# A change to a kernel

A Trainium2 kernel in raw Bass. Each change is traced through the code before it is run; then its result is given, and at the end why.

## The inputs

From the reference program:

~~~python
D_MODEL = 1024
BATCH = 1
SEQ = 256
DEPTH = 2
CONV_CH = D_MODEL // 2
CONV_WIDTH = 31
SB_HEADS = 8
SB_HEAD_DIM = 64
SB_WIDTH = SB_HEADS * SB_HEAD_DIM
Q_BLOCK = 128
EV_IN = 2 * CONV_CH + 3 * SB_WIDTH
EV_OUT_IN = CONV_CH + SB_WIDTH
LRU_WIDTH = D_MODEL
LRU_BLOCKS = 8
LRU_BLOCK_SIZE = LRU_WIDTH // LRU_BLOCKS
LRU_CONV_WIDTH = 4
LRU_C = 8.0
N_GROUPS = 4
EXPERTS_PER_GROUP = 4
N_EXPERTS = N_GROUPS * EXPERTS_PER_GROUP
TOP_K = 2
GROUP_SCORE_K = 2
D_FF_EXPERT = 512
MOE_BLOCK = 128
N_EVEN = (DEPTH + 1) // 2
N_ODD = DEPTH // 2
EPS = 1e-6
GRID_W = 64
CTX_LEN = 256
HEAD_DIM = 64
BLOCK = 128
WINDOW = 128
A_HEADS = 4
A_KV_HEADS = 2
B_HEADS = 4
B_KV_HEADS = 2
C_HEADS = 8
C_Q_RANK = 256
C_KV_RANK = 128
C_NOPE_DIM = 64
C_ROPE_DIM = 32
C_V_DIM = 64
D_MIX = (A_HEADS + B_HEADS) * HEAD_DIM + C_HEADS * C_V_DIM
D_FF = 4 * D_MODEL
ROPE_THETA = 10000.0
NORM_EPS = 1e-6
NEG_INF = -1e30
DEEPNORM_ALPHA = (2 * DEPTH) ** 0.25
DEEPNORM_BETA = (8 * DEPTH) ** -0.25
def setup_inputs(seed=0):
    out = dict(first_inputs(seed))
    for name, value in second_inputs(seed + 1).items():
        if name != "x":
            out[name + "_2"] = value
    return out
def setup_inputs(seed=0):
    import zlib
    import numpy as np
    out = dict(_drawn_inputs(seed))
    spreads = {}
    factors = {'ev_dw_b': 3.266,
     'ev_ln_g': 3.429,
     'ev_ln_b': 5.492,
     'ev_q_g': 2.865,
     'ev_k_g': 4.342,
     'od_conv_b': 2.675,
     'od_rg_b': 8.0,
     'od_ig_b': 4.665,
     'ctx_2': 6.501,
     'c_ctx_2': 2.748,
     'b_mod_2': 7.107,
     'sink_a_2': 64.0,
     'q_norm_b_2': 8.0,
     'k_norm_b_2': 8.0,
     'mla_q_norm_2': 8.0,
     'mla_kv_norm_2': 8.0,
     'w_uq_2': 5.377,
     'w_uk_2': 5.838}
    for name, (base, spread) in spreads.items():
        noise = np.random.default_rng([zlib.crc32(name.encode()), seed]).standard_normal(out[name].shape)
        drawn = base * np.exp(spread * noise) if base else spread * noise
        out[name] = __import__('jax').numpy.asarray(drawn.astype(out[name].dtype))
    for name, factor in factors.items():
        out[name] = (out[name] * factor).astype(out[name].dtype)
    return out
~~~

## The kernel

This version passes the check below. Parts that the changes do not touch are left out, as marked.

~~~python
import math
from contextlib import ExitStack
import numpy as np
import concourse.bass as bass
# ... lines 5 to 11 stand in the diff
ALPHA = 4.0 ** 0.25
PARAMS = [
    ("c", 8), ("c2", 8), ("cc2", 8), ("mod_b0", 48), ("mod_b1", 48), ("b_mod0", 48), ("b_mod1", 48),
    ("mixg0", 8), ("mixg1", 8), ("ffng0", 8), ("ffng1", 8), ("dww", 124), ("dwb", 4), ("lng", 4), ("lnb", 4),
    ("evq", 1), ("evk", 1), ("odw", 32), ("odb", 8), ("rgb", 8), ("igb", 8), ("lam", 8),
    ("qn0", 1), ("qn1", 1), ("kn0", 1), ("kn1", 1), ("mq0", 2), ("mq1", 2), ("mkv0", 1), ("mkv1", 1),
    ("l1g0", 8), ("l1g1", 8), ("l1b0", 8), ("l1b1", 8), ("l2g0", 8), ("l2g1", 8), ("l2b0", 8), ("l2b1", 8),
# ... lines 19 to 80 left out
class Tok:
    def __init__(self, sem, val):
        self.sem, self.val = sem, val
class Queue:
    def __init__(self, sem):
        self.sem, self.n, self.q, self.last, self.pending = sem, 0, [], None, []
    def __call__(self, fn, *after, sig=True):
        self.q.append((self.pending + list(after), fn, sig))
        self.pending = []
        if sig:
            self.n += 1
            self.last = Tok(self.sem, self.n)
            return self.last
    def emit(self, eng):
        self.regs = None
        self.run(eng, self.q, {})
    def run(self, eng, items, seen):
        def wait(after):
            for t in after:
                if t is None:
                    continue
                if isinstance(t, (list, tuple)):
                    wait(t)
                elif seen.get(t.sem.name, 0) < t.val:
                    eng.wait_ge(t.sem, t.val)
                    seen[t.sem.name] = t.val
        for item in items:
# ... lines 108 to 118 stand in the diff
            else:
                after, fn, sig = item
                wait(after)
                ins = fn(eng)
                if sig:
                    ins.then_inc(self.sem, 1)
class Load:
# ... lines 126 to 133 stand in the diff
class Turn:
    def __init__(self, slots):
        self.slots, self.i = slots, -1
    def take(self):
        self.i = (self.i + 1) % len(self.slots)
        return self.slots[self.i]
def build(nc, d):
    F32 = mybir.dt.float32
    ALU = mybir.AluOpType
    ACT = mybir.ActivationFunctionType
    AX = mybir.AxisListType
# ... lines 145 to 155 stand in the diff
        cnt = ctx.enter_context(nc.sbuf_tensor("cnt", [P, 16], mybir.dt.int32))
# ... lines 157 to 169 stand in the diff
        G = Queue(ctx.enter_context(nc.semaphore("s_pool")))
        XX = XXt[:, :].rearrange("p (k n) -> p k n", k=8)
        HH = HHt[:, :].rearrange("p (k n) -> p k n", k=8)
        def par_(name, i=0, n=1, rows=slice(0, P)):
            o, w = POFF[name]
            return par[rows, o + i:o + i + n]
        def con_(name, rows=slice(0, P), a=0, b=None):
            o, w = COFF[name]
            return con[rows, o + a:o + (w if b is None else b)]
        def tt(E, out, a, b, op, *after):
            return E(lambda e: e.tensor_tensor(out, a, b, op), *after)
        def ts(E, out, a, s1, s2, op0, op1, *after):
            if s2 is None:
                return E(lambda e: e.tensor_scalar(out, a, s1, None, op0), *after)
            return E(lambda e: e.tensor_scalar(out, a, s1, s2, op0, op1), *after)
        def stt(out, a, s, b, op0, op1, *after):
            return V(lambda e: e.scalar_tensor_tensor(out=out, in0=a, scalar=s, in1=b, op0=op0, op1=op1), *after)
        def cp(E, out, a, *after):
            return E(lambda e: e.tensor_copy(out, a), *after)
        def act(out, a, f, *after, scale=1.0, bias=0.0, accum=None):
            if accum is None:
                return A(lambda e: e.activation(out, a, f, bias=bias, scale=scale), *after)
            return A(lambda e: e.activation(out, a, f, bias=bias, scale=scale, accum_out=accum), *after)
        def mm(out, l, r, start, stop, *after, sig=False, skip=False):
            return T(lambda e: e.matmul(out, l, r, start=start, stop=stop, skip_group_check=skip), *after, sig=sig)
        def mms(out, pairs, *after):
            for i, (l, r) in enumerate(pairs):
                t = mm(out, l, r, i == 0, i == len(pairs) - 1, *(after if i == 0 else ()), sig=i == len(pairs) - 1)
            return t
        def tp(out, a, *after, sig=False):
            n = a.shape[0]
            return T(lambda e: e.transpose(out, a, con_("ident", slice(0, n), 0, n)), *after, sig=sig)
        def vrecip(out, a, *after):
            return V(lambda e: e.reciprocal(out, a), *after)
        def join():
            qs = (T, V, A, G)
            ends = [q.last for q in qs]
            for q in qs:
                q.pending = [t for t in ends if t is not None]
        def bc(ap, n):
            return ap.unsqueeze(1).broadcast_to([ap.shape[0], n, ap.shape[1]])
        class Chunk:
            def __init__(self, i):
                self.slot, self.released = i % NSLOT, None
                self.ready = Tok(slot_sem[self.slot], 16 * (i // NSLOT + 1))
# ... lines 215 to 227 stand in the diff
            for q in qs:
# ... lines 229 to 240 stand in the diff
                n = len(conds)
                self.acc, self.banks = [Slot(a) for a in acc], banks
                self.mod = modt[out][:, 0:48 * n].rearrange("p (j n) -> p j n", n=n)
                self.ends = []
                self.gen = self.parts(which, l, conds, parts, bias)
            def step(self, n=1):
                for _ in range(n):
                    next(self.gen, None)
            def end(self):
                for _ in self.gen:
                    pass
                return self.mod, self.ends
            def parts(self, which, l, conds, parts, bias):
                acc = self.acc
                for g in range(3):
                    on = [i for i in range(len(conds)) if g < parts[i]]
                    nxt = chunk(which, l, 0, g)
                    yield
                    for k in range(8):
                        ck = nxt
                        if k < 7:
                            nxt = chunk(which, l, k + 1, g)
# ... lines 263 to 285 left out
        loads = [(par[:, :], d["par"]), (con[:, :], d["con"]), (XX[:, :, 0:256], d["xT"])]
# ... lines 287 to 295 left out
        def rms_mod(x, gname, mod, s0, t_mod, t_x):
# ... lines 297 to 303 left out
            ends = []
# ... lines 305 to 310 left out
        def moe(l, mod, t_h, which, ml, conds, parts, bias, out):
            w = [MW]
            def wk(n):
                w[0] += n
                return work[:, w[0] - n:w[0]]
            bR = bank[0]
            rw = par_("rw", 0, 128).rearrange("p (k e) -> p k e", k=8)
            for t2 in range(2):
                t = mms(bR[:, 16 * t2:16 * t2 + 16], [(H1[:, k, P * t2:P * t2 + P], rw[:, k, :]) for k in range(8)], t_h)
            sc, bi, top, sel, gate, mask, pq = [wk(32) for _ in range(7)]
            c1, c2 = wk(128), wk(128)
            gs, gsel, den, rden = wk(8), wk(8), wk(2), wk(2)
# ... lines 323 to 325 left out
            def rank_below(out, v, n, lim, t):
                a = v.unsqueeze(2).broadcast_to([P, n, 4, 4])
                b = v.unsqueeze(3).broadcast_to([P, n, 4, 4])
# ... lines 329 to 331 left out
                tb = tt(V, x2, x2, lt.unsqueeze(1).broadcast_to([P, n, 4, 4]), MUL, tb)
                tb = tt(V, x1, x1, x2, ADD, ta, tb)
                tb = V(lambda e: e.tensor_reduce(out, x1, AX.X, ADD), tb)
                return ts(V, out, out, float(lim), None, ALU.is_lt, None, tb)
            t_s = act(sc, bR[:, 0:32], ACT.Sigmoid, t)
            t_b = tt(V, bi.rearrange("p (a e) -> p a e", a=2), sc.rearrange("p (a e) -> p a e", a=2), bc(par_("rb", 0, 16), 2), ADD, t_s)
            t_t = rank_below(g4(top), g4(bi), 8, 2, t_b)
            t = tt(V, sel, bi, top, MUL, t_t)
            t = V(lambda e: e.tensor_reduce(gs, g4(sel), AX.X, ADD), t)
            t_g = rank_below(g4(gsel), g4(gs), 2, 1, t)
# ... lines 342 to 348 stand in the diff
            bP = bank[1]
            mm(bP[:, 0:16], con_("strict"), mask[:, 0:16], True, True, t_m)
# ... lines 351 to 357 stand in the diff
            Y = [bank[4 + i // 2][:, 256 * (i % 2):256 * (i % 2) + 256] for i in range(8)]
            bs = Turn([Slot(bank[i]) for i in range(4)])
            for s in bs.slots:
                s.free = [t_s, t_pq, t_n]
            t_rows = []
            for a in range(2):
                for h in range(2):
                    b = bs.take()
                    for k in range(4):
                        t = tp(b.t[:, P * k:P * k + P], H1[:, 4 * h + k, P * a:P * a + P], b.free, t_h, sig=k == 3)
                    o_ = rows[:, a, 512 * h:512 * h + 512]
                    t_rows.append(act(o_, b.t[:, :], ACT.Copy, t) if h else cp(V, o_, b.t[:, :], t))
                    b.free = [t_rows[-1]]
            t_z = [V(lambda e, i=i: e.memset(bank[4 + i][:, :], 0.0)) for i in range(4)]
# ... lines 372 to 383 stand in the diff
                for a in range(2):
                    i = 16 * a + e
                    tg = ts(V, g.t[:, a, :], io, pq[:, i:i + 1], gate[:, i:i + 1], ALU.is_equal, MUL, t_pq, t_gate, g.free)
                for a in range(2):
                    i = 16 * a + e
                    t = ts(V, p.t[:, a, :], io, pq[:, i:i + 1], None, ALU.is_equal, None, p.free)
                return t, tg
            def spread(g, dst, tg):
                b = bs.take()
                for a in range(2):
                    t = tp(b.t[:, P * a:P * a + P], g.t[:, a, :], b.free, tg, sig=a == 1)
                g.free = [t]
# ... lines 396 to 402 stand in the diff
                    for k in range(4):
# ... lines 404 to 498 stand in the diff
            return ends, nxt
        def even(mod, t_h):
            w = [MW]
            def wk(n):
                w[0] += n
                return work[:, w[0] - n:w[0]]
            up = wk(4 * 286).rearrange("p (c n) -> p c n", c=4)
            cv = wk(1024).rearrange("p (c n) -> p c n", c=4)
            qT = wk(1024).rearrange("p (c n) -> p c n", c=4)
            kT = wk(1024).rearrange("p (c n) -> p c n", c=4)
            vt = wk(1024).rearrange("p (c n) -> p c n", c=2)
            sg = wk(1024).rearrange("p (c n) -> p c n", c=4)
            t0 = V(lambda e: e.memset(up[:, :, 0:30], 0.0))
            bs = Turn([Slot(b) for b in bank[0:7]])
            val = []
            t_u = []
            for j in range(2):
                ck = chunk("evin", j)
                b = bs.take()
                for m in range(2):
                    t = mms(b.t[:, 256 * m:256 * m + 256], [(ck.view(8)[:, k, P * m:P * m + P], H1[:, k, :]) for k in range(8)],
                            ck.ready, b.free, t_h)
                ck.released = t
# ... lines 522 to 559 left out
            for n, (dst, gain) in enumerate(((qT, gq), (kT, par_("evk")))):
                for j in range(2):
# ... lines 562 to 568 left out
                    pv = b.t[:, :].rearrange("p (m n) -> p m n", m=2)
# ... lines 570 to 603 left out
            st = con_("strict")
            two = lambda ap: ap.rearrange("p (a n) -> p a n", n=128)[:, 0:3:2, :]
            S_, B_ = {}, {}
            o_end = [None]
            pair = {}
            for i in range(10):
# ... lines 610 to 641 left out
                if i >= 2:
                    h = i - 2
                    c, r = h // 2, slice(64 * (h % 2), 64 * (h % 2) + 64)
                    x, tx = B_[h]
# ... lines 646 to 671 left out
        def project_out(name, src, mod, t_src):
            ends = []
            bs = Turn([Slot(b) for b in bank[0:7]])
            for j in range(4):
# ... lines 676 to 681 left out
                for m in range(2):
                    o_ = 2 * j + m
# ... lines 684 to 687 left out
        def odd(mod, t_h):
            w = [MW]
            def wk(n):
                w[0] += n
                return work[:, w[0] - n:w[0]]
# ... lines 693 to 697 left out
            th = wk(2048).rearrange("p (c n) -> p c n", c=8)
# ... lines 699 to 715 left out
            t0 = V(lambda e: e.memset(xp[:, :, 0:3], 0.0))
            bs = Turn([Slot(b) for b in bank[0:7]])
            t_x, t_y = {}, []
            def half(j):
# ... lines 720 to 725 left out
                pv = b.t[:, :].rearrange("p (m n) -> p m n", m=2)
# ... lines 727 to 764 left out
            ends = []
# ... lines 766 to 769 left out
        def mix2(l, mod, t_mod, t_x):
            last = l == 1
            w = [0]
            def wk(n):
                w[0] += n
                return work[:, w[0] - n:w[0]]
# ... lines 776 to 784 left out
            sq, t1, t2_ = wk(1024), wk(512), wk(512)
            s1 = m1t[:, 0:16].rearrange("p (k n) -> p k n", n=2)
            t = ts(V, s1, mod[:, 8:16, :], 1.0, None, ADD, None, t_mod)
            t_h = []
# ... lines 789 to 793 left out
            def proj(ck, cols, n, off=0, rows=None):
                b = bs.take()
                wv = ck.view(8)
                dst = (b.t[:, 0:n] if rows is None else b.t[rows, 0:n])
# ... lines 798 to 819 left out
            def values(ck, cols, dst):
                b = bs.take()
                wv = ck.view(8)
# ... lines 823 to 889 left out
            R = slice(64, 96)
# ... lines 891 to 903 left out
            wv = ck.t[:, 0:1536].rearrange("p (k n) -> p k n", k=2)
# ... lines 905 to 912 left out
            for h in range(0, 8, 2):
                b = bs.take()
                pv = b.t[R, :].rearrange("p (h n) -> p h n", h=2)
# ... lines 916 to 951 left out
            st = Turn([Slot(small[:, 16 + 4 * i:20 + 4 * i]) for i in range(5)])
# ... lines 953 to 960 left out
            SM, PT = {}, {}
            cur = [None]
            t_o = []
            for i in range(N + 3):
                if i < N:
# ... lines 966 to 982 left out
                    nm, den, rd = s4.t[:, 0:1], s4.t[:, 1:2], s4.t[:, 2:3]
                    p = pr.take()
                    if h < 4:
# ... lines 986 to 996 left out
                        te = cp(V, s.t[:, n:n + 1], par_(f"sink{l}", h), fr)
# ... lines 998 to 1009 left out
                if 2 <= i <= N + 1:
                    p, t, nk = SM[i - 2]
                    b = tb_.take()
                    for j in range(nk):
                        tl = tp(b.t[:, P * j:P * j + P], p.t[:, P * j:P * j + P], t, b.free, sig=j == nk - 1)
# ... lines 1015 to 1022 left out
                if i >= 3:
# ... lines 1024 to 1040 left out
                    tl = mms(o.t[64 * r:64 * r + 64, 0:128], [(vv(kt0 + j), x.t[:, P * j:P * j + P]) for j in range(nk)], t, dv, o.free)
# ... lines 1042 to 1047 left out
        def ln_res(n, sc, gname, bname, l, t_x):
            tmp = work[:, 0:4096].rearrange("p (k n) -> p k n", k=8)
# ... lines 1050 to 1064 left out
            ends = []
# ... lines 1066 to 1068 left out
            return ends
        def gated(dst, src, mod, j, n, ends, t, tmp_slot):
            s = tmp_slot.take()
            ta = []
            for q in range(n // 256):
                c = slice(256 * q, 256 * q + 256)
                ta.append(act(s.t[:, c], src[:, c], ACT.Copy, t, s.free, scale=mod[:, j, q:q + 1]))
            tv = stt(dst[:, 0:n], dst[:, 0:n], ALPHA, s.t[:, 0:n], MUL, ADD, ta)
            s.free = [tv]
            ends.append(tv)
            return ta
        def layer2(l, t_x, mod, t_mod, bg):
            last = l == 1
            n = 256 if last else 512
            t_o = mix2(l, mod, t_mod, t_x)
            join()
            bs = Turn([Slot(b) for b in bank])
            tmp = Turn([Slot(work[:, 512 * i:512 * i + 512]) for i in range(2)])
            ends = []
            for j in range(4):
                ck = chunk("wout", l, j)
                for m in range(2):
                    b = bs.take()
# ... lines 1092 to 1151 stand in the diff
        t_o = even(mod, t_h)
        join()
        t_x = project_out("evout", O1, mod, t_o)
        t_h = rms_mod(X1, "ffng0", mod, 24, t_mod, t_x)
        join()
        t_x, (mod, t_mod) = moe(0, mod, t_h, "mod", 1, cond1, [3], "mod_b1", 1)
        join()
        t_h = rms_mod(X1, "mixg1", mod, 0, t_mod, t_x)
        join()
        t_o = odd(mod, t_h)
        join()
        t_x = project_out("odout", O1, mod, t_o)
        t_h = rms_mod(X1, "ffng1", mod, 24, t_mod, t_x)
        join()
        t_x, (mod, t_mod) = moe(1, mod, t_h, "mod2", 0, cond2, [3, 3], "b_mod0", 0)
        ctx_after, ctx_at = T.last, len(chunks)
        join()
        bg = Modulation("mod2", 1, cond2, [3, 1], "b_mod1", 1, wacc, Turn([Slot(bank[7])]))
        t_x = layer2(0, [t_x, t_ctx], mod, t_mod, bg)
        mod, t_mod = bg.end()
        t_x = layer2(1, t_x, mod, t_mod, bg)
        assert len(plan) == NCHUNK
        block = ctx.enter_context(nc.Block())
        @block.sync
        def _(sp):
            for dst, src in loads:
                sp.dma_start(dst, src).then_inc(s_in, 16)
            for i, ck in enumerate(chunks):
                if i == ctx_at:
                    sp.wait_ge(ctx_after.sem, ctx_after.val)
                    sp.dma_start(XX[:, :, 256:512], d["cT"]).then_inc(s_ctx, 16)
                if i >= NSLOT:
                    r = chunks[i - NSLOT].released
                    sp.wait_ge(r.sem, r.val)
                sp.dma_start(ck.t, d["ws"][i]).then_inc(slot_sem[ck.slot], 16)
            for t in t_x:
                sp.wait_ge(t.sem, t.val)
            sp.dma_start(d["out"], XX[:, :, 0:256]).then_inc(s_out, 16)
            sp.wait_ge(s_out, 16)
        @block.tensor
        def _(pe):
            T.emit(pe)
        @block.vector
        def _(dve):
            V.emit(dve)
        @block.scalar
        def _(a):
            A.emit(a)
        @block.gpsimd
        def _(pool):
            G.emit(pool)
    return plan
def lay_out(x, plan):
# ... lines 1205 to 1208 left out
    def tiles(w, c0, c1):
        w = w[:, c0:c1]
        return w.reshape(-1, P, w.shape[1]).transpose(1, 0, 2)
    X = {k: f(v) for k, v in x.items()}
    def one(key):
        n = key[0]
        if n in ("mod", "mod2"):
            w = X["mod_w" if n == "mod" else "w_mod_2"][key[1]]
            _, l, k, g = key
# ... lines 1218 to 1220 left out
        if n == "evout":
            return tiles(X["ev_out_w"][0], 256 * key[1], 256 * key[1] + 256)
        if n == "odin":
            return tiles(X["od_in_w"][0], 256 * key[1], 256 * key[1] + 256)
        if n == "odout":
            return tiles(X["od_out_w"][0], 256 * key[1], 256 * key[1] + 256)
        if n in ("w1", "w3"):
            return tiles(X["ex_" + n][key[1], key[2]][512 * key[3]:512 * key[3] + 512], 0, 512)
        if n == "w2":
            return tiles(X["ex_w2"][key[1], key[2]], 512 * key[3], 512 * key[3] + 512)
        if n == "rgig":
            return np.concatenate([X["od_rg_w"][0], X["od_ig_w"][0]], 0).transpose(1, 0, 2)
        if n == "win":
            w = tiles(X["w_in_2"][key[1]], 256 * key[2], min(1440, 256 * key[2] + 256))
# ... lines 1235 to 1237 left out
        if n == "uq":
            return tiles(X["w_uq_2"][key[1]], 0, 768)
        if n == "ukv":
            return np.concatenate([X["w_uk_2"][key[1]], X["w_uv_2"][key[1]]], 1)
        if n == "wout":
            return tiles(X["w_out_2"][key[1]], 256 * key[2], 256 * key[2] + 256)
        if n == "fc1":
# ... lines 1245 to 1251 stand in the diff
        if key[0] == "win" and key[2] == 5:
            ws[i].reshape(P, 8, 256)[:, :, 0:160] = a
        else:
            a = a.reshape(P, -1)
            ws[i, :, 0:a.shape[1]] = a
    par = np.zeros((P, NPAR), np.float32)
# ... lines 1258 to 1294 left out
def kernel(**inputs):
# ... lines 1296 to 1303 left out
    plan = build(nc, d)
# ... lines 1305 to 1308 left out
~~~

## The check

Each version is built for the chip and then run in the instruction-level simulator with its race detector on. The run must end, and the outputs must be finite and agree with the reference within bounds. A version can fail by a data race, a semaphore race, a deadlock, NaN or inf, wrong values, a read of memory that it has not written, or a refusal by the build. The simulator fills memory that was never written with NaN and refuses most reads of bytes that still belong to an earlier tile.

## Change 1, to the kernel above

~~~diff
--- before.py
+++ after.py
@@ -5,7 +5,7 @@
 from concourse import mybir
 P = 128
 CW = 2048
-NSLOT = 10
+NSLOT = 7
 NCHUNK = 24 * 4 + 14 + 13 + 2 * 96 + 2 * 44
 CAP = 128
 EPS = 1e-6
@@ -108,11 +108,10 @@
             if isinstance(item, Load):
                 wait([item.after])
                 if self.regs is None:
-                    self.regs = [eng.alloc_register(f"n{i}_{self.sem.name}") for i in range(16)]
-                for i in range(0, 16, 4):
-                    eng.reg_load(self.regs[i:i + 4], item.ap[0:1, i:i + 4])
+                    self.regs = [eng.alloc_register(f"n{i}_{self.sem.name}") for i in range(4)]
+                eng.reg_load(self.regs, item.ap[0:1, 0:4])
             elif isinstance(item, Above):
-                with eng.If_lt(self.regs[item.reg], item.limit + 1):
+                with eng.If_lt(self.regs[0], item.limit + 1):
                     eng.drain().then_inc(self.sem, item.n)
                 with eng.Else():
                     self.run(eng, item.items, dict(seen))
@@ -126,8 +125,8 @@
     def __init__(self, ap, after):
         self.ap, self.after = ap, after
 class Above:
-    def __init__(self, reg, limit, items, n):
-        self.reg, self.limit, self.items, self.n = reg, limit, items, n
+    def __init__(self, limit, items, n):
+        self.limit, self.items, self.n = limit, items, n
 class Slot:
     def __init__(self, t):
         self.t, self.free = t, []
@@ -145,11 +144,15 @@
     MUL, ADD, MAX, MIN, SUB = ALU.mult, ALU.add, ALU.max, ALU.min, ALU.subtract
     plan = []
     with ExitStack() as ctx:
+        R = mybir.dt.float32r
+        WORK = 26624
+        big = [("ring", NSLOT * CW), ("HH", 8 * 512), ("work", WORK)]
         def sb(name, n):
             return ctx.enter_context(nc.sbuf_tensor(name, [P, n], F32))
-        ring = sb("ring", NSLOT * CW)
+        with ExitStack() as first:
+            ring, HHt, work = [first.enter_context(nc.sbuf_tensor(n, [P, w], F32)) for n, w in big]
+        halves = {n: ctx.enter_context(nc.sbuf_tensor(n + "_halves", [P, w], R)) for n, w in big}
         XXt = sb("XX", 8 * 512)
-        HHt = sb("HH", 8 * 512)
         par = sb("par", NPAR)
         con = sb("con", NCON)
         modt = [sb(f"modt{i}", 96) for i in range(2)]
@@ -157,13 +160,12 @@
         m1t = sb("m1t", 32)
         condt = sb("condt", 24)
         small = sb("small", 256)
-        WORK = 20480
-        work = sb("work", WORK)
         bank = [ctx.enter_context(nc.psum_tensor(f"bank{i}", [P, 512], F32)) for i in range(8)]
         slot_sem = [ctx.enter_context(nc.semaphore(f"s_slot{i}")) for i in range(NSLOT)]
         s_ctx = ctx.enter_context(nc.semaphore("s_ctx"))
         s_in = ctx.enter_context(nc.semaphore("s_in"))
         s_out = ctx.enter_context(nc.semaphore("s_out"))
+        s_more = [ctx.enter_context(nc.semaphore(f"s_more{i}")) for i in range(4)]
         T = Queue(ctx.enter_context(nc.semaphore("s_pe")))
         V = Queue(ctx.enter_context(nc.semaphore("s_dve")))
         A = Queue(ctx.enter_context(nc.semaphore("s_act")))
@@ -215,13 +217,45 @@
                 self.t = ring[:, self.slot * CW:(self.slot + 1) * CW]
             def view(self, k):
                 return self.t.rearrange("p (k n) -> p k n", k=k)
+        def r_(ap):
+            return halves[ap.tensor.name][:, ap.offset:ap.offset + ap.shape[1]]
+        def split(hi, lo, src, E, *after):
+            th = act(r_(hi), src, ACT.Copy, *after)
+            return [th, tt(E, r_(lo), src, hi, SUB, th)]
+        class Halves:
+            def __init__(self, hi, lo, c):
+                self.hi, self.lo, self.free = hi, lo, []
+                self.h, self.l = [r_(a).rearrange("p (k c) -> p k c", c=c) for a in (hi, lo)]
+        def mm3(out, l, r, start, stop, *after, sig=False):
+            mm(out, l[0], r[0], start, False, *after)
+            mm(out, l[0], r[1], False, False)
+            return mm(out, l[1], r[0], False, stop, sig=sig)
+        class Stream:
+            def __init__(self, keys, bufs, c, pool=False):
+                self.keys, self.bufs, self.c, self.pool = list(keys), Turn([Slot(b) for b in bufs]), c, pool
+                self.q, self.n = [], 0
+                for _ in range(len(bufs) - 1):
+                    self.feed()
+            def feed(self):
+                if not self.keys:
+                    return
+                ck, s = chunk(*self.keys.pop(0)), self.bufs.take()
+                h = Halves(s.t, ck.t, self.c)
+                self.n += 1
+                h.t = split(s.t, ck.t, ck.t, G if self.pool and self.n % 3 == 0 else V, ck.ready, s.free)
+                h.ck, h.s = ck, s
+                self.q.append(h)
+            def take(self):
+                return self.q.pop(0)
+            def done(self, h, t):
+                h.ck.released, h.s.free = t, [t]
+                self.feed()
         chunks = []
         def chunk(*key):
             plan.append(key)
             chunks.append(Chunk(len(chunks)))
             return chunks[-1]
-        def above(reg, limit, body, slots):
-            frees = [list(s.free) for s in slots]
+        def above(limit, body):
             qs = (T, V, A)
             held = [(q.q, q.n) for q in qs]
             assert not any(q.pending for q in qs)
@@ -229,12 +263,9 @@
                 q.q = []
             body()
             for q, (items, n) in zip(qs, held):
-                if q.n > n:
-                    items.append(Above(reg, limit, q.q, q.n - n))
-                    q.last = Tok(q.sem, q.n)
+                items.append(Above(limit, q.q, q.n - n))
+                q.last = Tok(q.sem, q.n)
                 q.q = items
-            for s, f in zip(slots, frees):
-                s.free = f + list(s.free)
         banks = Turn([Slot(b) for b in bank])
         class Modulation:
             def __init__(self, which, l, conds, parts, bias, out, acc, banks):
@@ -342,7 +373,7 @@
             t_m = tt(V, g4(mask), g4(top), gsel.unsqueeze(2).broadcast_to([P, 8, 4]), MUL, t_g)
             t = tt(V, sel, mask, sc, MUL, t_m)
             t = V(lambda e: e.tensor_reduce(den, sel.rearrange("p (a e) -> p a e", a=2), AX.X, ADD), t)
-            t = vrecip(rden, den, t)
+            t = t_d = vrecip(rden, den, t)
             t = tt(V, gate.rearrange("p (a e) -> p a e", a=2), sel.rearrange("p (a e) -> p a e", a=2),
                    rden.unsqueeze(2).broadcast_to([P, 2, 16]), MUL, t)
             t_gate = t
@@ -351,7 +382,8 @@
             mms(bP[:, 16:32], [(con_("strict"), mask[:, 16:32]), (con_("ones"), mask[:, 0:16])])
             t = mms(bP[:, 32:48], [(con_("ones"), mask[:, 0:16]), (con_("ones"), mask[:, 16:32])])
             t_pq = stt(pq, bP[:, 0:32], 1.0, mask, ADD, MUL, t)
-            t_n = cp(V, cnt[0:1, :], bP[0:1, 32:48], t)
+            t_n = V(lambda e: e.tensor_reduce(den[0:1, 0:1], bP[0:1, 32:48], AX.X, MAX), t, t_d)
+            t_n = cp(V, cnt[0:1, 0:4], den[0:1, 0:1].broadcast_to([1, 4]), t_n)
             for q in (T, V, A):
                 q.q.append(Load(cnt, t_n))
             rows = work[:, 0:2048].rearrange("p (a n) -> p a n", a=2)
@@ -372,12 +404,10 @@
             k8 = lambda ap: ap.rearrange("p (k c) -> p k c", c=CAP)
             Pm, Pg = [[Slot(k8(wk(2 * CAP))) for _ in range(2)] for _ in range(2)]
             PT = [Slot(wk(256)) for _ in range(2)]
-            xg = [Slot(k8(wk(1024))) for _ in range(2)]
+            xg = [Halves(wk(1024), wk(1024), CAP) for _ in range(2)]
             yg = [Slot(wk(1024)) for _ in range(2)]
-            sl, ag, aT = Slot(wk(512)), Slot(wk(512)), Slot(k8(wk(512)))
-            Pm_, Pg_, PT_ = Slot(k8(wk(2 * CAP))), Slot(k8(wk(2 * CAP))), Slot(wk(256))
-            xg_, yg_ = Slot(k8(wk(1024))), Slot(wk(1024))
-            aT_ = Slot(k8(wk(512)))
+            sl, ag, aT = Slot(wk(512)), Slot(wk(512)), Halves(wk(512), wk(512), CAP)
+            assert w[0] <= WORK - 4 * CW
             tok = {}
             def pick(e, r, p, g):
                 io = con_("iota", a=CAP * r, b=CAP * r + CAP)
@@ -396,7 +426,7 @@
                 te = act(dst.t, b.t[:, 0:256], ACT.Copy, t, dst.free)
                 b.free = [te]
                 return te
-            def gather(p, x, tp_):
+            def gather(p, x, tp_, whole=False):
                 ends = []
                 for h in range(2):
                     b = bs.take()
@@ -404,95 +434,130 @@
                         o_ = 4 * h + k
                         t = mms(b.t[:, P * k:P * k + P], [(rows[:, a, P * o_:P * o_ + P], p.t[:, a, :]) for a in range(2)],
                                 b.free, t_rows, tp_)
-                    pv = b.t[:, :].rearrange("p (k c) -> p k c", k=4)
-                    o_ = x.t[:, 4 * h:4 * h + 4, :]
-                    te = act(o_, pv, ACT.Copy, t, x.free) if h else cp(V, o_, pv, t, x.free)
-                    b.free = [te]
-                    ends.append(te)
+                    c = slice(512 * h, 512 * h + 512)
+                    b.free = [cp(V, x.hi[:, c], b.t[:, :], t, x.free)] if whole else split(x.hi[:, c], x.lo[:, c], b.t[:, :], V, t, x.free)
+                    ends.append(b.free)
                 p.free = [t]
                 return ends
-            def up(e, cks, x, tx):
-                b1, b3 = bs.take(), bs.take()
-                for j in range(2):
-                    for b, ck in ((b1, cks[2 * j]), (b3, cks[2 * j + 1])):
-                        for k in range(4):
-                            t = mm(b.t[:, :], x.t[:, 4 * j + k, :], ck.view(4)[:, k, :], j == k == 0, j == 1 and k == 3,
-                                   ck.ready, b.free, tx, sig=k == 3)
-                        if b is b1:
-                            t1 = t
-                x.free = [t]
+            def swiglu(b1, b3, t1, t3):
                 te = act(sl.t, b1.t[:, :], ACT.Silu, t1, sl.free)
                 b1.free = [te]
-                te = tt(V, ag.t, sl.t, b3.t[:, :], MUL, te, t, ag.free)
+                te = tt(V, ag.t, sl.t, b3.t[:, :], MUL, te, t3, ag.free)
                 sl.free = b3.free = [te]
                 return te
-            def turn(dst, ta):
+            def turn(dst, ta, whole=False):
                 b = bs.take()
                 for f in range(4):
                     t = tp(b.t[:, P * f:P * f + P], ag.t[:, P * f:P * f + P], ta, b.free, sig=f == 3)
                 ag.free = [t]
-                te = act(dst.t, b.t[:, :].rearrange("p (k c) -> p k c", k=4), ACT.Copy, t, dst.free)
-                b.free = [te]
-                return te
-            def down(cks, a, ta, y):
-                ends = []
-                for j in range(2):
-                    b = bs.take()
-                    t = mms(b.t[:, :], [(a.t[:, f, :], cks[j].view(4)[:, f, :]) for f in range(4)], cks[j].ready, b.free, ta)
-                    o_ = y.t[:, 512 * j:512 * j + 512]
-                    te = act(o_, b.t[:, :], ACT.Copy, t, y.free) if j else cp(V, o_, b.t[:, :], t, y.free)
-                    b.free = [te]
-                    ends.append(te)
-                a.free = [t]
-                return ends
+                b.free = [cp(V, dst.hi, b.t[:, :], t, dst.free)] if whole else split(dst.hi, dst.lo, b.t[:, :], V, t, dst.free)
+                return b.free
             def scatter(y, ty, pt, t_pt, last):
                 for o_ in range(8):
                     t = mm(Y[o_], y.t[:, P * o_:P * o_ + P], pt.t, False, last, ty, t_pt, t_z, sig=o_ == 7, skip=True)
                 y.free = pt.free = [t]
                 return t
-            def h_part(e):
-                cks = [chunk(n, l, e, j) for j in range(2) for n in ("w1", "w3")]
-                tok["a", e] = up(e, cks, xg[e % 2], tok["xg", e])
-                ta = tok["a", e]
-                def body():
-                    t, tg = pick(e, 1, Pm_, Pg_)
-                    tok["tg", e] = tg
-                    tx = gather(Pm_, xg_, t)
-                    tok["x", e] = turn(aT_, up(e, cks, xg_, tx))
-                if e > 0:
-                    t_y = scatter(yg[(e - 1) % 2], tok["y", e - 1], PT[(e - 1) % 2], tok["PT", e - 1], False)
-                tok["aT", e] = turn(aT, ta)
-                above(e, CAP, body, bs.slots + [sl, ag])
-                for ck in cks:
-                    ck.released = Tok(T.sem, T.n)
-            def w2_part(e):
-                cks = [chunk("w2", l, e, j) for j in range(2)]
-                tok["y", e] = down(cks, aT, tok["aT", e], yg[e % 2])
-                def body():
-                    t = spread(Pg_, PT_, tok["tg", e])
-                    ty = down(cks, aT_, tok["x", e], yg_)
-                    scatter(yg_, ty, PT_, t, False)
-                above(e, CAP, body, bs.slots)
-                for ck in cks:
-                    ck.released = Tok(T.sem, T.n)
+            def yrow(y, j, b, t):
+                o_ = y.t[:, 512 * j:512 * j + 512]
+                b.free = [act(o_, b.t[:, :], ACT.Copy, t, y.free) if j else cp(V, o_, b.t[:, :], t, y.free)]
+                return b.free
+            def up(e):
+                x = xg[e % 2]
+                bt = [bs.take(), bs.take()]
+                tl = [None, None]
+                for j in range(2):
+                    for i, b in enumerate(bt):
+                        h = st.take()
+                        for k in range(4):
+                            q = 4 * j + k
+                            t = mm3(b.t[:, :], (x.h[:, q, :], x.l[:, q, :]), (h.h[:, k, :], h.l[:, k, :]), q == 0, q == 7,
+                                    h.t, b.free, tok["xg", e], sig=k == 3)
+                        tl[i] = t
+                        if (i, j) == (1, 1):
+                            x.free = [t]
+                            tok["a"] = swiglu(*bt, *tl)
+                        st.done(h, t)
+            def down(e):
+                ends = []
+                for j in range(2):
+                    b, h = bs.take(), st.take()
+                    for f in range(4):
+                        t = mm3(b.t[:, :], (aT.h[:, f, :], aT.l[:, f, :]), (h.h[:, f, :], h.l[:, f, :]), f == 0, f == 3,
+                                h.t, b.free, tok["aT"], sig=f == 3)
+                    ends.append(yrow(yg[e % 2], j, b, t))
+                    st.done(h, t)
+                aT.free = [t]
+                tok["y", e] = ends
             def ahead(e):
                 t, tg = tok["P", e]
                 tok["xg", e] = gather(Pm[e % 2], xg[e % 2], t)
                 tok["PT", e] = spread(Pg[e % 2], PT[e % 2], tg)
+            def beyond(t):
+                bufs = [Slot(work[:, WORK - CW * (i + 1):WORK - CW * i]) for i in range(2)]
+                for s in bufs:
+                    s.free = [t]
+                keys = [(e, (n, l, e, j)) for e in range(16) for n, j in (("w1", 0), ("w3", 0), ("w1", 1), ("w3", 1), ("w2", 0), ("w2", 1))]
+                loads = []
+                def load():
+                    i = len(loads)
+                    if i < len(keys):
+                        s, sem, at = bufs[i % 2], s_more[2 * l + i % 2], plan.index(keys[i][1])
+                        A(lambda e: e.dma_start(s.t, d["ws"][at]).then_inc(sem, 16), s.free, sig=False)
+                        loads.append((s, Tok(sem, 16 * (i // 2 + 1))))
+                load()
+                load()
+                n = 0
+                x, a, y, pm, pg, pt = xg[0], aT, yg[0], Pm[0], Pg[0], PT[0]
+                k_ = lambda ap: ap.rearrange("p (k c) -> p k c", c=CAP)
+                for e in range(16):
+                    t, tg = pick(e, 1, pm, pg)
+                    tx = gather(pm, x, t, True)
+                    t_pt = spread(pg, pt, tg)
+                    bt, tl = [bs.take(), bs.take()], [None, None]
+                    for j in range(2):
+                        for i, b in enumerate(bt):
+                            s, ready = loads[n]
+                            wv = s.t.rearrange("p (k n) -> p k n", k=4)
+                            for k in range(4):
+                                t = mm(b.t[:, :], k_(x.hi)[:, 4 * j + k, :], wv[:, k, :], j == k == 0, j == 1 and k == 3, ready, b.free, tx, sig=k == 3)
+                            s.free, tl[i] = [t], t
+                            load()
+                            n += 1
+                    x.free = [t]
+                    ta = turn(a, swiglu(*bt, *tl), True)
+                    ty = []
+                    for j in range(2):
+                        s, ready = loads[n]
+                        wv = s.t.rearrange("p (k n) -> p k n", k=4)
+                        b = bs.take()
+                        t = mms(b.t[:, :], [(k_(a.hi)[:, f, :], wv[:, f, :]) for f in range(4)], ready, b.free, ta)
+                        s.free = [t]
+                        ty.append(yrow(y, j, b, t))
+                        load()
+                        n += 1
+                    a.free = [t]
+                    scatter(y, ty, pt, t_pt, e == 15)
             bg = Modulation(which, ml, conds, parts, bias, out, [HH[:, :, 256:512], XX[:, :, 256:512]], bs)
+            keys = [(n, l, e, j) for e in range(16) for n, j in (("w1", 0), ("w3", 0), ("w1", 1), ("w3", 1), ("w2", 0), ("w2", 1))]
+            st = Stream(keys, [work[:, WORK - CW * (i + 1):WORK - CW * i] for i in range(4)], 512, True)
             tok["P", 0] = pick(0, 0, Pm[0], Pg[0])
             ahead(0)
             for e in range(16):
                 bg.step()
                 if e < 15:
                     tok["P", e + 1] = pick(e + 1, 0, Pm[(e + 1) % 2], Pg[(e + 1) % 2])
-                h_part(e)
+                up(e)
+                if e > 0:
+                    scatter(yg[(e - 1) % 2], tok["y", e - 1], PT[(e - 1) % 2], tok["PT", e - 1], False)
+                tok["aT"] = turn(aT, tok["a"])
                 bg.step()
                 if e < 15:
                     ahead(e + 1)
-                w2_part(e)
-            t_y = scatter(yg[1], tok["y", 15], PT[1], tok["PT", 15], True)
+                down(e)
             nxt = bg.end()
+            done = scatter(yg[1], tok["y", 15], PT[1], tok["PT", 15], True)
+            above(CAP, lambda: beyond(done))
+            t_y = T.last
             ends = []
             for o_ in range(8):
                 ends.append(stt(X1[:, o_, :], Y[o_], mod[:, 40 + o_, 0:1], X1[:, o_, :], MUL, ADD, t_y))
@@ -1092,60 +1157,82 @@
                     t = mms(b.t[:, 0:n], [(ck.view(8)[:, k, P * m:P * m + P], HH[:, k, 0:n]) for k in range(8)], ck.ready, b.free, t_o)
                     b.free = gated(XX[:, 2 * j + m, :], b.t, mod, 16 + 2 * j + m, n, ends, t, tmp)
                 ck.released = t
+            keys = []
+            for f in range(4):
+                keys += [("fc1", l, 4 * f + j) for j in range(4)] + [("fc2", l, f, j) for j in range(4)]
+            st = Stream(keys, [work[:, WORK - CW * (i + 1):WORK - CW * i] for i in range(2 + 2 * l)], 256)
             join()
             t_x = ln_res(n, None, "l1g", "l1b", l, ends)
             s1 = m1t[:, 16:32].rearrange("p (k n) -> p k n", n=2)
             t = ts(V, s1[:, :, 0:n // 256], mod[:, 32:40, 0:n // 256], 1.0, None, ADD, None)
+            off = [0]
+            def area(m):
+                off[0] += m
+                return work[:, off[0] - m:off[0]]
+            Hh = area(4096)
+            Fh, Fl = area(4096), area(4096)
+            Yc = area(4096).rearrange("p (f n) -> p f n", f=8)
+            rl, tmp = [Turn([Slot(area(512)) for _ in range(2)]) for _ in range(2)]
+            assert off[0] <= WORK - 4 * CW
+            X = Halves(Hh, HHt[:, :], 512)
+            F = Halves(Fh, Fl, 512)
             t_h = []
+            t0 = A.last
             for k in range(8):
+                th = []
                 for q in range(n // 256):
                     c = slice(256 * q, 256 * q + 256)
-                    t_h.append(ts(V, HH[:, k, c], XX[:, k, c], s1[:, k, q:q + 1], mod[:, 24 + k, q:q + 1], MUL, ADD, t, t_x[k]))
+                    th.append(ts(V, HH[:, k, c], XX[:, k, c], s1[:, k, q:q + 1], mod[:, 24 + k, q:q + 1], MUL, ADD, t, t_x[k]))
+                c = slice(512 * k, 512 * k + n)
+                t_h.append(split(Hh[:, c], HHt[:, c], HHt[:, c], V, th, t_x))
             join()
-            F = work[:, 0:8192].rearrange("p (f n) -> p f n", f=16)
-            Yc = work[:, 8192:12288].rearrange("p (f n) -> p f n", f=8)
-            rl = Turn([Slot(work[:, 12288 + 512 * i:12800 + 512 * i]) for i in range(2)])
-            tmp = Turn([Slot(work[:, 13312 + 512 * i:13824 + 512 * i]) for i in range(2)])
             bs = Turn([Slot(b) for b in bank[0:7]])
             ends, t_f2, t_yc = [], None, {}
-            for f in range(2):
+            for f in range(4):
                 t_f = []
-                for j in range(8):
-                    ck = chunk("fc1", l, 8 * f + j)
+                for j in range(4):
+                    w_ = st.take()
                     for m in range(2):
-                        b = bs.take()
-                        t = mms(b.t[:, 0:n], [(ck.view(8)[:, k, P * m:P * m + P], HH[:, k, 0:n]) for k in range(8)], ck.ready, b.free, t_h)
+                        b, c = bs.take(), slice(P * m, P * m + P)
+                        for k in range(8):
+                            t = mm3(b.t[:, 0:n], (w_.h[:, k, c], w_.l[:, k, c]), (X.h[:, k, 0:n], X.l[:, k, 0:n]), k == 0, k == 7,
+                                    w_.t, b.free, t_h[k], sig=k == 7)
                         s = rl.take()
                         ta = act(s.t[:, 0:n], b.t[:, 0:n], ACT.Relu, t, s.free)
                         b.free = [ta]
-                        tv = tt(V, F[:, 2 * j + m, 0:n], s.t[:, 0:n], s.t[:, 0:n], MUL, ta, t_f2)
-                        s.free = [tv]
-                        t_f.append(tv)
-                    ck.released = t
+                        tv = tt(V, s.t[:, 0:n], s.t[:, 0:n], s.t[:, 0:n], MUL, ta)
+                        c = slice(512 * (2 * j + m), 512 * (2 * j + m) + n)
+                        t_f.append(split(Fh[:, c], Fl[:, c], s.t[:, 0:n], V, tv, t_f2))
+                        s.free = t_f[-1]
+                    st.done(w_, t)
                     bg.step()
-                for o_ in range(8):
-                    ck = chunk("fc2", l, f, o_)
-                    v = ck.view(16)
-                    b = bs.take()
-                    for k in range(16):
-                        t = mm(b.t[:, 0:n], v[:, k, :], F[:, k, 0:n], k == 0, k == 15, ck.ready, b.free, t_f[k], sig=k == 15)
-                    ck.released = t
-                    if f == 0:
-                        t_yc[o_] = act(Yc[:, o_, 0:n], b.t[:, 0:n], ACT.Copy, t)
-                        b.free = [t_yc[o_]]
-                    else:
-                        s = tmp.take()
-                        tv = tt(V, s.t[:, 0:n], b.t[:, 0:n], Yc[:, o_, 0:n], ADD, t, t_yc[o_], s.free)
-                        b.free = [tv]
-                        gated(XX[:, o_, :], s.t, mod, 40 + o_, n, ends, tv, Turn([Slot(Yc[:, o_, :])]))
-                        s.free = [ends[-1]]
+                for j in range(4):
+                    w_ = st.take()
+                    for m in range(2):
+                        o_, b, c = 2 * j + m, bs.take(), slice(P * m, P * m + P)
+                        for k in range(8):
+                            t = mm3(b.t[:, 0:n], (w_.h[:, k, c], w_.l[:, k, c]), (F.h[:, k, 0:n], F.l[:, k, 0:n]), k == 0, k == 7,
+                                    w_.t, b.free, t_f[k], sig=k == 7)
+                        if f == 0:
+                            t_yc[o_] = act(Yc[:, o_, 0:n], b.t[:, 0:n], ACT.Copy, t)
+                            b.free = [t_yc[o_]]
+                        elif f < 3:
+                            t_yc[o_] = tt(V, Yc[:, o_, 0:n], b.t[:, 0:n], Yc[:, o_, 0:n], ADD, t, t_yc[o_])
+                            b.free = [t_yc[o_]]
+                        else:
+                            s = tmp.take()
+                            tv = tt(V, s.t[:, 0:n], b.t[:, 0:n], Yc[:, o_, 0:n], ADD, t, t_yc[o_], s.free)
+                            b.free = [tv]
+                            gated(XX[:, o_, :], s.t, mod, 40 + o_, n, ends, tv, Turn([Slot(Yc[:, o_, :])]))
+                            s.free = [ends[-1]]
+                    st.done(w_, t)
                     bg.step()
                 t_f2 = t
             join()
             t_x = ln_res(n, None, "l2g", "l2b", l, ends)
             join()
             return t_x
-        wacc = [work[:, WORK - 4096 + 2048 * i:WORK - 2048 + 2048 * i].rearrange("p (k n) -> p k n", k=8) for i in range(2)]
+        wacc = [work[:, WORK - 8192 + 2048 * i:WORK - 6144 + 2048 * i].rearrange("p (k n) -> p k n", k=8) for i in range(2)]
         mod, t_mod = Modulation("mod", 0, cond1, [3], "mod_b0", 0, wacc, Turn([Slot(bank[7])])).end()
         t_h = rms_mod(X1, "mixg0", mod, 0, t_mod, t_in)
         join()
@@ -1245,7 +1332,7 @@
             return tiles(X["w_fc1_2"][key[1]], 256 * key[2], 256 * key[2] + 256)
         if n == "fc2":
             _, l, h, o = key
-            return tiles(X["w_fc2_2"][l][2048 * h:2048 * h + 2048], P * o, P * o + P)
+            return tiles(X["w_fc2_2"][l][1024 * h:1024 * h + 1024], 256 * o, 256 * o + 256)
     ws = np.zeros((len(plan), P, CW), np.float32)
     for i, key in enumerate(plan):
         a = one(key)
~~~

### Trace

1. Inventory, in diff order.
   - `NSLOT` goes 10 → 7.
   - `Load` reads 4 registers of `cnt`; `Above` tests `regs[0]`.
   - `ring`, `HH` and `work` are opened in an inner stack, closed, and opened again as float32r `halves`; `WORK` becomes 26624.
   - `s_more` adds four semaphores.
   - New helpers are `r_`, `split`, `Halves`, `mm3` and `Stream`. `above` drops its slot bookkeeping.
   - The moe count becomes one maximum. `xg` and `aT` get hi/lo halves. `up` and `down` use the stream, and overflow moves to `beyond`.
   - In `layer2`, fc1/fc2 run in 4 steps over streamed halves. `wacc` moves, and the fc2 packing changes.

2. Space. Before, in words: 20480 + 4096 + 4096 + 20480 = 49152. After: ring 7·2048 = 14336, HH 4096, work 26624, XX 4096, again 49152. Growth is zero. `first` closes before `halves` opens with the same three widths in the same order and nothing between, so each pair sits on the same bytes. `r_` maps by name and column offset, so `r_(work[:, a:b])` covers the bytes of `work[:, a:b]`.

3. float32r operands. Who writes the bytes `mm3` reads? `th = act(r_(hi), ...)` writes hi as float32r; `tt(E, r_(lo), src, hi, SUB, th)` writes lo. For a ring chunk lo is in place over `ck.t`. Could the subtraction overwrite before ScalarE reads? It waits `th`, so no. `h.t` holds both tokens and `mm3` waits on both. PSUM sources have one PSUM input and one SBUF input, on VectorE. GpSimd takes `split` only inside `Stream`, where all operands are SBUF, so the PSUM prohibition in the Trainium skill's PSUM page is not touched.

4. Stream buffers in moe. Construction takes buffers 0, 1, 2. The first `done` feeds buffer 3 with an empty free list. The second feeds buffer 0 with `[t]` of the first chunk. In the last trips `keys` is empty and `feed` returns. Chunk reuse: `h.ck.released = t` is the T token of its last matmul, and T had waited for ScalarE and VectorE/GpSimd, so SP's overwrite is ordered after all readers.

5. Seven ring slots: can SP and ScalarE block each other? A wait for chunk i needs chunk i−7 released earlier in program order. Let m be a held modulation chunk. In the first trip the stream holds m−3..m−1. `up` consumes these and m+1, feeding m+1..m+4; the largest needs m−3, already consumed. A step then consumes m and may open m+5. `down` consumes m+2 and m+3, feeding m+6 and m+7; m+7 needs m, already issued. The exact yields of `parts` are left out. In layer2 the lead is 1 chunk for l=0 and 3 for l=1, no larger than in moe. How many chunks the left-out parts of mix2 and odd hold is not printed.

6. moe work area. After `MW` come 500 printed words plus 1024 + 512 + 4096 + 2048 + 1024 + 1024 = 9728. The old list there was 10496, so the low part shrinks. Stream buffers occupy 18432..26624, and the new assert guards that edge.

7. The count. `tensor_reduce(den[0:1, 0:1], bP[0:1, 32:48], MAX)` waits `t_d`, the reciprocal that reads den. The copy fills `cnt[0:1, 0:4]`, which is exactly what `Load` reads. If any expert exceeds 128 tokens, `beyond` handles ranks 128..255 of every expert; those without any give zero selections.

8. Dropped slot bookkeeping in `above`. In the skipped path a body token proves only its own engine drained. Is any `bs` slot taken later? `nxt = bg.end()` stands before `above`; afterwards VectorE reads Y on `T.last`, then callers join T, V, A and G. No stale slot list is used. T's drain follows the final scatter, so Y is complete.

9. Drain counts. T per expert: gather 8, spread 1, up 4, turn 1, down 2, scatter 1 = 17, times 16 = 272. V: 4+2+1+1+1 = 9, total 144. A: 3, total 48. `n` is computed as `q.n - n`, so both branches agree. Is an increment of 272 encodable? The Trainium skill does not say; this remains a residual risk.

10. `beyond` loads. Loads 0 and 1 wait `done`, the last T token, so both stream buffers are idle. Semaphores are `s_more[2l]` and `s_more[2l+1]`, with thresholds 16, 32, ..., 768. A later load on a buffer waits for that buffer's matmul token, which itself waited for the earlier load. One transfer per semaphore is in flight, as the Trainium skill's DMA page requires. `plan.index` finds every key, since the stream has popped all 96. T uses load n+1 already issued, so ScalarE waiting on group n forms no cycle.

11. layer2 regions. Hh 0..4096, Fh/Fl to 12288, Yc to 16384, rl and tmp to 18432 = WORK − 8192. For l=0 the stream uses 22528..26624 and `wacc` 18432..22528. For l=1 the stream takes 18432..26624, after `bg.end()` and a join following mix2. ln_res uses 0..4096 as tmp, which is Hh: does `split` overwrite it early? Its Copy takes `th, t_x`, all the ends of ln_res. Closed by that argument.

12. F reuse across f. At f=1 the write of Fh waits `t_f2`, the last fc2 matmul of f=0; Fl waits `th`. `s.free = t_f[-1]` protects rl. Yc: f=0 copy, f=1,2 in-place add on `t_yc`, f=3 add into tmp; gated overwrites Yc only after `tv`. Values: 4 × 1024 rows, 4 chunks of 256 columns, matching `tiles(...[1024*h:...], 256*o, ...)`. Chunk count stays 16+16, total 44, so the assert holds.

13. Context load. `ctx_after = T.last` lies after the bg matmuls and the scatter as before, and now after the `above` block too, so it covers the same T accesses.

14. Numerics. hi·hi + hi·lo + lo·hi drops only lo·lo. Start is set on the first product of a bank and stop on the last; interleaved b1 and b3 are separate banks.

15. Weighing. The riskiest new access is the in-place lo over the ring chunk, closed by `th` and by `released = t`. Next come the aliased float32r tensors, closed by identical allocation order, and the 272 increment, which no page decides. No certain fault was found; the forecast is a pass.

Verdict before the run: it passes the check (chance of passing: 75 in 100).

### Result

The version read memory that it had not written, or went out of bounds.

~~~text
RuntimeError: Attempt to read data for sbuf tensor work (id: 8) accessed memory that's potentially conflicting with
  - work_halves (line 154, 
~~~

## Trying a fix

The message, cut after "work_halves (line 154,", refuses a read made through `work` of bytes that `work_halves` holds. In `split`, `th = act(r_(hi), src, ...)` writes hi through the float32r tensor. The next line, `tt(E, r_(lo), src, hi, SUB, th)`, then reads those bytes through the float32 tensor. The wait on `th` orders the two, but the simulator goes by the tensor that wrote. Every `hi` lies in `work`, which fits the name printed. `src` is still held by the tensor that filled it when both instructions read it. The repair must read hi through its writer, in `split`, which serves every caller. The printed `whole=True` paths write and read hi as float32 and `mm3` reads only halves, so no other printed place shows the slip.

~~~diff
--- before.py
+++ after.py
@@ -222,5 +222,5 @@
         def split(hi, lo, src, E, *after):
             th = act(r_(hi), src, ACT.Copy, *after)
-            return [th, tt(E, r_(lo), src, hi, SUB, th)]
+            return [th, tt(E, r_(lo), src, r_(hi), SUB, th)]
         class Halves:
             def __init__(self, hi, lo, c):
~~~

The subtraction now reads hi through `work_halves`, the tensor that ScalarE wrote, at the same offset and width, still after `th`. Counts, tokens and the space total stay as they were. The new risk is a float32r input to `tensor_tensor` on VectorE and GpSimd, though both already write that dtype here. A second fault may lie behind the first, in later aliased reads, the branch or the left-out lines. A pass remains more likely than not. Chance of passing: 72 in 100.

The patched version passed the check.

The run confirms that reading `r_(hi)` satisfies the check, with float32r accepted as an input of `tensor_tensor`; the patched version was not run on a chip. The patch only quiets the ownership check: the subtraction reads the same bytes after the same wait on `th`. It adds no order, gives up no overlap and no part of the change, and the printed code shows no other place to mend.

## Why change 1 failed

The deciding rule is the simulator's, stated with the check: most reads are refused where the bytes still belong to another tensor. Before the change each tensor had bytes of its own, and the kernel gave none of them a second name. By the code a chip would not be harmed by this read, since the subtraction already waits on the semaphore of the activation that wrote the bytes. That was not run on a chip.

The trace in hindsight. Step 3 went wrong. It quoted both lines of `split` and, of the subtraction, asked whether it could overwrite the source too early; the name under which `hi` is read was never tested. Step 2 had rightly established that `work` and `work_halves` share bytes, but no later step asked under which name those bytes were last written. Step 15 then counted the aliased tensors as closed "by identical allocation order", though that identity is what makes the read conflict.

The recounts hold: 49152 words before and after, 9728 against 10496 words in the two lists of moe (the 500 words of step 6 are in neither sum), drains of 272, 144 and 48, thresholds up to 768. The 272 increment of step 9, called a residual risk, stands unchanged in the patched version, which passed. The result does not show which branch of `above` was taken, and for a chip the increment is not run.

To carry over. When a change lays a second tensor over the same bytes to give them another dtype, check for every read that it uses the name under which those bytes were last written; a semaphore wait and equal addresses do not satisfy the simulator's ownership check.
